# A change to a kernel

A Trainium2 kernel in raw Bass. Each change is traced through the code before it is run; then its result is given, and at the end why.

## The reference

~~~python
import jax
import jax.numpy as jnp
from jax import lax
import numpy as np
D_MODEL = 1024
BATCH = 1
SEQ = 512
DEPTH = 1
CHUNK = 64
EPS = 1e-6
NEG_INF = -1e30
CONV_CH = 512
CONV_K = 31
N_Q_HEADS = 8
N_KV_HEADS = 2
HEAD_DIM = 64
Q_GROUP = N_Q_HEADS // N_KV_HEADS
ATTN_WIDTH = N_Q_HEADS * HEAD_DIM
KV_WIDTH = N_KV_HEADS * HEAD_DIM
WINDOW = 128
WINDOW_CHUNKS = WINDOW // CHUNK
BAND = WINDOW_CHUNKS * CHUNK
N_BRANCH = 2
OFF_CONV = 0
OFF_Q = OFF_CONV + 2 * CONV_CH
OFF_K = OFF_Q + ATTN_WIDTH
OFF_V = OFF_K + KV_WIDTH
OFF_GATE = OFF_V + KV_WIDTH
IN_COLS = OFF_GATE + N_BRANCH * D_MODEL
PEER_HEADS = 8
PEER_NKEYS = 128
PEER_N = PEER_NKEYS * PEER_NKEYS
PEER_QDIM = 256
PEER_HALF = PEER_QDIM // 2
PEER_TOPK = 16
PEER_BLOCK = 128
N_MOD = 6
kernel_name = "hybrid_conv_swa_peer_block"
def rms_norm(x, g):
    x32 = x.astype(jnp.float32)
    y = x32 * lax.rsqrt(jnp.mean(x32 * x32, axis=-1, keepdims=True) + EPS)
    return (y * g.astype(jnp.float32)).astype(x.dtype)
def layer_norm(x, g, b):
    x32 = x.astype(jnp.float32)
    mu = jnp.mean(x32, axis=-1, keepdims=True)
    var = jnp.mean(jnp.square(x32 - mu), axis=-1, keepdims=True)
    y = (x32 - mu) * lax.rsqrt(var + EPS)
    return (y * g.astype(jnp.float32) + b.astype(jnp.float32)).astype(x.dtype)
def alibi_slopes(n):
    return jnp.asarray(2.0 ** (-8.0 * np.arange(1, n + 1) / n), dtype=jnp.float32)
def conformer_conv(a, w_dw, b_dw, ln_g, ln_b, w_pw):
    u = a[..., :CONV_CH] * jax.nn.sigmoid(a[..., CONV_CH:])
    y = lax.conv_general_dilated(
        u, w_dw[:, None, :].astype(u.dtype), window_strides=(1,),
        padding=[(CONV_K - 1, 0)],
        dimension_numbers=("NWC", "WIO", "NWC"), feature_group_count=CONV_CH)
    y = layer_norm(y + b_dw, ln_g, ln_b)
    return jax.nn.silu(y) @ w_pw
def _band(t):
    n_chunks = t.shape[1]
    tp = jnp.pad(t, ((0, 0), (WINDOW_CHUNKS - 1, 0), (0, 0), (0, 0), (0, 0)))
    return jnp.concatenate([tp[:, w:w + n_chunks] for w in range(WINDOW_CHUNKS)], axis=2)
def window_attention(q, k, v, sinks):
    b, s, _ = q.shape
    n_chunks = s // CHUNK
    q = q.reshape(b, n_chunks, CHUNK, N_KV_HEADS, Q_GROUP, HEAD_DIM) * (HEAD_DIM ** -0.5)
    kb = _band(k.reshape(b, n_chunks, CHUNK, N_KV_HEADS, HEAD_DIM))
    vb = _band(v.reshape(b, n_chunks, CHUNK, N_KV_HEADS, HEAD_DIM))
    scores = jnp.einsum("bcqkgd,bcjkd->bkgcqj", q, kb).astype(jnp.float32)
    qi = jnp.arange(CHUNK)[:, None]
    j = jnp.arange(BAND)[None, :]
    dist = jnp.abs(qi + (WINDOW_CHUNKS - 1) * CHUNK - j).astype(jnp.float32)
    valid = (jnp.arange(n_chunks)[:, None] + j // CHUNK - (WINDOW_CHUNKS - 1)) >= 0
    slopes = alibi_slopes(N_Q_HEADS).reshape(N_KV_HEADS, Q_GROUP)
    scores = scores - slopes[:, :, None, None, None] * dist
    scores = jnp.where(valid[:, None, :], scores, NEG_INF)
    sink = sinks.astype(jnp.float32).reshape(N_KV_HEADS, Q_GROUP)[None, :, :, None, None, None]
    m = jnp.maximum(jnp.max(scores, axis=-1, keepdims=True), sink)
    p = jnp.exp(scores - m)
    p = p / (jnp.sum(p, axis=-1, keepdims=True) + jnp.exp(sink - m))
    o = jnp.einsum("bkgcqj,bcjkd->bcqkgd", p.astype(vb.dtype), vb)
    return o.reshape(b, s, ATTN_WIDTH)
def peer(xn, w_pq, sub_keys, u, v):
    b, s, d = xn.shape
    t = b * s
    xf = xn.reshape(t, d)
    q = (xf @ w_pq).reshape(t, PEER_HEADS, 2, PEER_HALF)
    sc = jnp.einsum("thpd,hpnd->thpn", q, sub_keys).astype(jnp.float32)
    vals, idx = lax.top_k(sc, PEER_TOPK)
    cand = (vals[:, :, 0, :, None] + vals[:, :, 1, None, :]).reshape(t, PEER_HEADS, PEER_TOPK * PEER_TOPK)
    cidx = (idx[:, :, 0, :, None] * PEER_NKEYS + idx[:, :, 1, None, :]).reshape(t, PEER_HEADS, PEER_TOPK * PEER_TOPK)
    best, pos = lax.top_k(cand, PEER_TOPK)
    eidx = jnp.take_along_axis(cidx, pos, axis=-1)
    g = jax.nn.softmax(best, axis=-1).astype(xn.dtype)
    n_blk = t // PEER_BLOCK
    eidx = eidx.reshape(n_blk, PEER_BLOCK, PEER_HEADS * PEER_TOPK)
    g = g.reshape(n_blk, PEER_BLOCK, PEER_HEADS * PEER_TOPK)
    xb = xf.reshape(n_blk, PEER_BLOCK, d)
    def block(args):
        xt, it, gt = args
        ue = jnp.take(u, it, axis=0)
        act = jax.nn.gelu(jnp.einsum("td,tkd->tk", xt, ue), approximate=False) * gt
        ve = jnp.take(v, it, axis=0)
        return jnp.einsum("tk,tkd->td", act, ve)
    out = lax.map(block, (xb, eidx, g))
    return out.reshape(b, s, d)
def setup_inputs(seed: int = 0) -> dict:
    key = jax.random.key(seed)
    ks = jax.random.split(key, 24)
    f32 = jnp.float32
    nrm = lambda k, shape, sc: jax.random.normal(k, shape, f32) * sc
    return {
        "x": nrm(ks[0], (BATCH, SEQ, D_MODEL), 1.0),
        "c": nrm(ks[1], (BATCH, D_MODEL), 1.0),
        "w_ada": nrm(ks[2], (DEPTH, D_MODEL, N_MOD * D_MODEL), D_MODEL ** -0.5),
        "b_ada": nrm(ks[3], (DEPTH, N_MOD * D_MODEL), 0.02),
        "g_norm1": 1.0 + nrm(ks[4], (DEPTH, D_MODEL), 0.02),
        "w_in": nrm(ks[5], (DEPTH, D_MODEL, IN_COLS), D_MODEL ** -0.5),
        "w_dw": nrm(ks[6], (DEPTH, CONV_K, CONV_CH), CONV_K ** -0.5),
        "b_dw": nrm(ks[7], (DEPTH, CONV_CH), 0.02),
        "ln_g": 1.0 + nrm(ks[8], (DEPTH, CONV_CH), 0.02),
        "ln_b": nrm(ks[9], (DEPTH, CONV_CH), 0.02),
        "w_conv_out": nrm(ks[10], (DEPTH, CONV_CH, D_MODEL), CONV_CH ** -0.5),
        "w_attn_out": nrm(ks[11], (DEPTH, ATTN_WIDTH, D_MODEL), ATTN_WIDTH ** -0.5),
        "attn_sinks": nrm(ks[12], (DEPTH, N_Q_HEADS), 0.5),
        "w_out": nrm(ks[13], (DEPTH, D_MODEL, D_MODEL), D_MODEL ** -0.5),
        "g_norm2": 1.0 + nrm(ks[14], (DEPTH, D_MODEL), 0.02),
        "w_pq": nrm(ks[15], (DEPTH, D_MODEL, PEER_HEADS * PEER_QDIM), D_MODEL ** -0.5),
        "sub_keys": nrm(ks[16], (DEPTH, PEER_HEADS, 2, PEER_NKEYS, PEER_HALF), PEER_HALF ** -0.5),
        "peer_u": nrm(ks[17], (DEPTH, PEER_N, D_MODEL), D_MODEL ** -0.5),
        "peer_v": nrm(ks[18], (DEPTH, PEER_N, D_MODEL), PEER_TOPK ** -0.5),
        "g_final": 1.0 + nrm(ks[19], (D_MODEL,), 0.02),
    }
def reference(x, c, w_ada, b_ada, g_norm1, w_in, w_dw, b_dw, ln_g, ln_b, w_conv_out, w_attn_out,
              attn_sinks, w_out, g_norm2, w_pq, sub_keys, peer_u, peer_v, g_final):
    cond = jax.nn.silu(c)
    h = x
    for l in range(DEPTH):
        mod = (cond @ w_ada[l] + b_ada[l])[:, None, :]
        shift1, scale1, gate1, shift2, scale2, gate2 = jnp.split(mod, N_MOD, axis=-1)
        n1 = rms_norm(h, g_norm1[l]) * (1 + scale1) + shift1
        z = n1 @ w_in[l]
        branch_a = conformer_conv(z[..., OFF_CONV:OFF_Q], w_dw[l], b_dw[l], ln_g[l], ln_b[l], w_conv_out[l])
        attn = window_attention(z[..., OFF_Q:OFF_K], z[..., OFF_K:OFF_V], z[..., OFF_V:OFF_GATE], attn_sinks[l])
        branch_b = attn @ w_attn_out[l]
        gates = jax.nn.sigmoid(z[..., OFF_GATE:])
        merged = gates[..., :D_MODEL] * branch_a + gates[..., D_MODEL:] * branch_b
        h = h + gate1 * (merged @ w_out[l])
        n2 = rms_norm(h, g_norm2[l]) * (1 + scale2) + shift2
        h = h + gate2 * peer(n2, w_pq[l], sub_keys[l], peer_u[l], peer_v[l])
    return rms_norm(h, g_final)
_drawn_inputs = setup_inputs
def setup_inputs(seed=0):
    import zlib
    import numpy as np
    out = dict(_drawn_inputs(seed))
    spreads = {}
    factors = {'b_ada': 2.745,
     'g_norm1': 5.462,
     'b_dw': 6.081,
     'ln_g': 27.589,
     'ln_b': 27.118,
     'attn_sinks': 8.0,
     'g_norm2': 16.569,
     'g_final': 7.839}
    for name, (base, spread) in spreads.items():
        noise = np.random.default_rng([zlib.crc32(name.encode()), seed]).standard_normal(out[name].shape)
        drawn = base * np.exp(spread * noise) if base else spread * noise
        out[name] = jnp.asarray(drawn.astype(out[name].dtype))
    for name, factor in factors.items():
        out[name] = (out[name] * factor).astype(out[name].dtype)
    return out
~~~

## The kernel

This version passes the check below. Parts that the changes do not touch are left out, as marked.

~~~python
import math
import numpy as np
import concourse.bass as bass
from concourse import mybir
from contextlib import ExitStack
P = 128
D = 1024
T = 512
KT = D // P
# ... lines 10 to 15 stand in the diff
KEYS = 256
PH = 8
NK = 128
TOPK = 16
SLOTS = PH * TOPK
# ... lines 21 to 32 left out
R_CONV, R_GATE, R_PROJ, R_WOUT, R_PQ, ROUNDS = 0, 1, 3, 4, 5, 7
MODS = 6
CAND = 65
N_RMS1 = 0
N_CONV = 1
# ... lines 38 to 44 stand in the diff
N_G2 = N_TOK + 2 * TB + 2
N_LIST = N_G2 + 2
BANKS = 4
def build(nc, stream, wada, wqkv, skT, xT, cols, rows, biasd, identd, puT, pu, pv, gmat, hsave, out):
    f32, f32r, i32, u32 = mybir.dt.float32, mybir.dt.float32r, mybir.dt.int32, mybir.dt.uint32
    ALU, ACT, AX = mybir.AluOpType, mybir.ActivationFunctionType, mybir.AxisListType
    NEG = -3.0e38
    with ExitStack() as ctx:
        def sb(name, shape, dt=f32):
            return ctx.enter_context(nc.sbuf_tensor(name, shape, dt))
        def sem(name):
            return ctx.enter_context(nc.semaphore(name))
        big = sb("big", [P, 4 * D * 4])
        wring = big[:, 0:8 * D].rearrange("p (s j k c) -> p s j k c", s=4, j=2, k=KT)
        hT = big[:, 8 * D:12 * D].rearrange("p (k t) -> p k t", k=KT)
        nT = big[:, 12 * D:16 * D].rearrange("p (k t) -> p k t", k=KT)
# ... lines 61 to 64 left out
        bias = low[:, 2 * D:4 * D].rearrange("p (h k) -> p h k", k=KEYS)
# ... lines 66 to 69 left out
        ones = sb("ones", [P, P])
        eps = sb("eps", [P, 1])
        cond = sb("cond", [P, KT])
        mod = sb("mod", [P, 6 * KT])
        coef = sb("coef", [P, 2, KT])
# ... lines 75 to 77 left out
        attnT = sb("attnT", [P, PAIRS, T])
# ... lines 79 to 102 left out
        gates = front.enter_context(nc.sbuf_tensor("gates", [P, 2 * KT, T], f32))
        PADT = T + TAPS - 1
        WORK = CT * PADT + CT * T + 2 * T + PAIRS * T + T
        W = front.enter_context(nc.sbuf_tensor("work", [P, WORK], f32))
        u = W[:, 0:CT * PADT].rearrange("p (m t) -> p m t", m=CT)
        o0 = CT * PADT
        y = W[:, o0:o0 + CT * T].rearrange("p (m t) -> p m t", m=CT)
        o0 += CT * T
        sg = W[:, o0:o0 + 2 * T].rearrange("p (m t) -> p m t", m=2)
        o0 += 2 * T
        qT = W[:, o0:o0 + PAIRS * T].rearrange("p (m t) -> p m t", m=PAIRS)
# ... lines 114 to 120 stand in the diff
        Vs = sb("Vs", [P, 2, 2, D], f32r)
        b_ada, g1, g2 = colv[:, 0:48], colv[:, 48:56], colv[:, 56:64]
        b_dw, ln_g, ln_b = colv[:, 64:68], colv[:, 68:72], colv[:, 72:76]
        w_dw = colv[:, 76:76 + CT * TAPS].rearrange("p (m k) -> p m k", m=CT)
        ccol = colv[:, 200:208]
# ... lines 126 to 134 left out
        A4 = attnT[:, :, :].rearrange("p m (b h k) -> p m b h k", h=PH, k=TOPK)
# ... lines 136 to 155 left out
        row = big[:, 8 * D:16 * D].rearrange("p (s f) -> p s f", f=D)
        acc = low[:, 0:2 * D].rearrange("p (a d) -> p a d", a=2)
        yout = low[:, 2 * D:4 * D].rearrange("p (a d) -> p a d", a=2)
        graw = att[:, 0:8 * DT].rearrange("p (s h a t) -> p s h a t", s=2, h=PIECES, a=4)
# ... lines 160 to 166 stand in the diff
        late_here = sem("late_here")
        out_done = [sem(f"out_done{e}") for e in range(2)]
        w_here = [sem(f"w_here{s}") for s in range(4)]
        pair_begun = sem("pair_begun")
# ... lines 171 to 174 left out
        tile_done = sem("tile_done")
        bank_free = [sem(f"bank_free{b}") for b in range(BANKS)]
        mod_done = sem("mod_done")
        mod_ready = sem("mod_ready")
        sq_ready, sq_used = sem("sq_ready"), sem("sq_used")
        scaled = sem("scaled")
        n_ready = sem("n_ready")
        gate_done, gate_taken = sem("gate_done"), sem("gate_taken")
        gates_ready = sem("gates_ready")
        s_done, s_biased = sem("s_done"), sem("s_biased")
        nmx_ready, exp_done, p_ready = sem("nmx_ready"), sem("exp_done"), sem("p_ready")
        pt_done, pt_ready = sem("pt_done"), sem("pt_ready")
        o_done, o_ready = sem("o_done"), sem("o_ready")
        dve_step = sem("dve_step")
# ... lines 189 to 194 stand in the diff
        sm_in, sm_exp = sem("sm_in"), sem("sm_exp")
        list_in = sem("list_in")
        xhi_ready, xlo_ready = sem("xhi_ready"), sem("xlo_ready")
        oh_ready, oh_used, g_taken = sem("oh_ready"), sem("oh_used"), sem("g_taken")
# ... lines 199 to 211 left out
        def freed(eng, n):
            eng.wait_ge(bank_free[n % BANKS], n // BANKS + 1)
        block = ctx.enter_context(nc.Block())
        @block.sync
        def _(sp):
            sp.dma_start(colv[:, :], cols).then_inc(small_here, 16)
            def load_round(r, wait):
                for s in range(4):
                    if wait:
                        sp.wait_ge(pair_begun, r * 4 + s - 2)
                    sp.dma_start(wring[:, s, :, :, :].rearrange("p a b c -> p (a b c)"),
                                 stream[bass.ds(r * 4 + s, 1), :, :].rearrange("a p f -> (a p) f")
                                 ).then_inc(w_here[s], 16)
# ... lines 225 to 232 left out
            with sp.Fori(1, 2 * KT // 4) as g:
# ... lines 234 to 236 left out
            with sp.Fori(2 * KT // 4, MODS * KT // 4) as g:
# ... lines 238 to 240 left out
            sp.wait_ge(ada_used, MODS * KT)
            sp.dma_start(bias, biasd).then_inc(late_here, 16)
            sp.dma_start(skw, skT).then_inc(late_here, 16)
            with sp.Fori(1, ROUNDS) as r:
                load_round(r, True)
            for w in range(2 * TB - 4, 2 * TB):
                freed(sp, N_TOK + w)
# ... lines 248 to 257 left out
            with sp.Fori(0, PIECES // PRING) as r:
                for i, k in enumerate((None, 0, 1, 2)):
                    sp.wait_ge(ulo_early, r * 4 + i + 1)
                    load_u(r * 4 + i + 2, i % 2)
                    if k is not None:
# ... lines 263 to 287 left out
            with sp.Fori(0, TURNS - 1) as g:
# ... lines 289 to 298 left out
        def _(pool):
            nc.gpsimd.memset(ones[:, :], 1.0).then_inc(consts, 1)
            nc.gpsimd.memset(eps[:, :], EPS).then_inc(consts, 1)
            nc.gpsimd.memset(u[:, :, 0:TAPS - 1], 0.0).then_inc(consts, 1)
            nc.gpsimd.iota(iotan[:, :], pattern=[[1, NK]], base=0, channel_multiplier=0,
                           allow_small_or_imprecise_dtypes=True).then_inc(consts, 1)
            for k in range(KT):
                pool.wait_ge(xhi_ready, k + 1)
                nc.gpsimd.tensor_tensor(xs[:, 1, k, :], nT[:, k, P:T], xs[:, 0, k, :].bitcast(f32), ALU.subtract
# ... lines 308 to 311 left out
            with pool.Fori(0, PH // 2) as h2:
                for e in range(2):
# ... lines 314 to 321 left out
                    for half, dst in enumerate((isel, jsel)):
                        x = hot[:, half]
                        pstep(nc.gpsimd.tensor_tensor(x, x, vidf[e][:, :, half, :].unsqueeze(2)
                                                      .broadcast_to([P, TB, TOPK, TOPK]), ALU.mult))
                        for w in (8, 4, 2):
                            pstep(nc.gpsimd.tensor_tensor(x[:, :, :, 0:w], x[:, :, :, 0:w], x[:, :, :, w:2 * w],
                                                          ALU.add))
                        i = nc.gpsimd.tensor_tensor(dst[:, :, bass.ds(h, 1), :].rearrange("p b a k -> p b (a k)"),
                                                    x[:, :, :, 0], x[:, :, :, 1], ALU.add)
# ... lines 331 to 339 left out
            with pool.Fori(0, EARLY // 2) as n2:
# ... lines 341 to 357 left out
            with pool.Fori(1, SLOTS // ROWBUF) as group:
                fetch(pu, group * ROWBUF, 0, True)
            with pool.Fori(0, SLOTS // ROWBUF) as group:
                fetch(pv, group * ROWBUF, SLOTS, True)
        @block.tensor
        def _(pe):
            def bank(n):
                if n >= BANKS:
                    pe.wait_ge(bank_free[n % BANKS], n // BANKS)
                return ps[:, n % BANKS, :]
            def column_sums(n, sq0, count):
                o = bank(n)
                for k in range(count):
                    pe.wait_ge(sq_ready, sq0 + k + 1)
                    mm = nc.tensor.matmul(o, ones[:, :], sq[:, (sq0 + k) % 2, :], start=(k == 0), stop=(k == count - 1))
                    mm.then_inc(sq_used if k < count - 1 else tile_done, 1)
# ... lines 374 to 384 stand in the diff
                return mm
            pe.wait_ge(consts, 1)
# ... lines 387 to 397 stand in the diff
                mm = product(bank(N_QKV + j), lambda k: qkvw[:, j, k, :], lambda k: nT[:, k, :])
                mm.then_inc(tile_done, 1)
            o = bank(N_QKV + 5)
            for b in range(TB):
# ... lines 402 to 411 stand in the diff
            def att_scores(a):
# ... lines 413 to 418 stand in the diff
                                          kT[e * HD:(e + 1) * HD, k0:(b + 1) * P], start=True, stop=True)
                mm.then_inc(s_done, 1)
            def gate_tile(a):
                s, j = a % 8 // 2, a % 2
                if j == 0:
                    pe.wait_ge(w_here[s], (a // 8 + R_GATE + 1) * 16)
                if a >= 2:
                    pe.wait_ge(gate_taken, a - 1)
                mm = product(ps[:, 4 + a % 2, :], lambda k: wring[:, s, j, k, :], lambda k: nT[:, k, :], begins=j == 0)
                mm.then_inc(gate_done, 1)
            def att_out(a):
                b, m = divmod(a, PAIRS)
# ... lines 431 to 439 left out
                if a + 2 < TB * PAIRS:
                    att_scores(a + 2)
                if a + 1 < TB * PAIRS:
                    gate_tile(a + 1)
                pe.wait_ge(pt_ready, a + 1)
                if m == 0 and b >= 1:
                    pe.wait_ge(o_ready, b)
# ... lines 447 to 451 left out
                if m == PAIRS - 1:
                    mm.then_inc(o_done, 1)
            att_scores(0)
            att_scores(1)
            gate_tile(0)
# ... lines 457 to 476 stand in the diff
                for j in range(2):
                    mm = product(bank(N_WOUT + 2 * s + j), lambda k: wring[:, s, j, k, :], lambda k: gates[:, k, :],
# ... lines 479 to 492 stand in the diff
                    pe.wait_ge(sc_ready, r * 4 + s + 1)
                    for b in range(TB):
                        for half in range(2):
                            mm = nc.tensor.matmul(
                                ps[:, 4 + b // 2, ((b % 2) * 2 + half) * NK:((b % 2) * 2 + half + 1) * NK],
# ... lines 498 to 501 left out
            for w in range(2 * TB + 2):
                b, half = divmod(w, 2)
                src, b = (hT, b) if b < TB else (nT, 0)
                o = bank(N_TOK + w)
# ... lines 506 to 508 left out
                mm.then_inc(tile_done, 1)
            pe.wait_ge(mod_ready, 4)
            for half in range(2):
                o = bank(N_G2 + half)
                for q in range(4):
                    mm = nc.tensor.matmul(o[:, q * P:(q + 1) * P], ones[:, :], diag[:, 4 * half + q, :],
                                          start=True, stop=True)
                mm.then_inc(tile_done, 1)
            pe.wait_ge(list_in, 1)
            for q, src in enumerate((isel, jsel, gw)):
                o = bank(N_LIST + q)
# ... lines 520 to 522 left out
                mm.then_inc(tile_done, 1)
            for q in range(3):
                freed(pe, N_LIST + q)
            nc.tensor.sem_inc(oh_used, 4)
            def hidden(n, e, early=False):
# ... lines 528 to 532 left out
                for k in range(KT):
                    hi, lo = (Us[:, e, w, k * P:(k + 1) * P] for w in range(2))
                    for a, b in ((hi, 0), (hi, 1), (lo, 0)):
                        mm = nc.tensor.matmul(ps[:, 6 + e, 0:DT], a, xs[:, b, k, :],
                                              start=(k == 0 and a is hi and b == 0), stop=(k == KT - 1 and a is lo))
                mm.then_inc(u_done, 1)
            pe.wait_ge(xlo_ready, KT)
            with pe.Fori(0, PIECES // PRING) as it:
                for i in range(24):
# ... lines 542 to 544 left out
                    for t in range(4):
                        mm = nc.tensor.matmul(ps[:, c, t * P:(t + 1) * P], ohj[:, 4 * c + t, :], ohi[:, 4 * c + t, :],
# ... lines 547 to 550 left out
            def output(o, e, last=False):
                pe.wait_ge(alo_ready, o + (1 + 3))
                pe.wait_ge(vlo_ready, o + (1 + 4))
                for b in range(DB):
                    hi, lo = (As[:, e, w, b * P:(b + 1) * P] for w in range(2))
                    for a, w in ((hi, 0), (hi, 1), (lo, 0)):
                        for half in range(2):
                            mm = nc.tensor.matmul(ps[:, 2 * b + half, :], a, Vs[:, e, w, half * T:(half + 1) * T],
                                                  start=False, stop=(last and a is lo))
# ... lines 560 to 570 left out
            for b in range(2 * DB):
                nc.tensor.matmul(ps[:, b, :], zeros[:, :], gfin[:, 0:T], start=True, stop=False)
            with pe.Fori(0, TURNS - 1) as g:
# ... lines 574 to 576 left out
        def _(act):
# ... lines 578 to 580 left out
            def squares(src, n0, used, count, need):
                for k in range(count):
                    need(k)
                    if k >= 2:
                        act.wait_ge(sq_used, used + k - 1)
                    f(sq[:, (n0 + k) % 2, :], src(k), ACT.Square).then_inc(sq_ready, 1)
            def root(n, count):
                act.wait_ge(tile_done, n + 1)
                f(std, ps[:, n % BANKS, :], ACT.Sqrt, bias=eps[:, 0:1], scale=1.0 / count
                  ).then_inc(bank_free[n % BANKS], 1)
            def modulate(stage, shift0):
                for k in range(KT):
                    act.wait_ge(scaled, stage * KT + k + 1)
                    f(nT[:, k, :], nT[:, k, :], ACT.Identity, scale=coef[:, stage, k:k + 1],
                      bias=mod[:, shift0 + k:shift0 + k + 1]).then_inc(n_ready, 1)
# ... lines 596 to 599 left out
            act.wait_ge(mod_ready, 1)
            modulate(0, 0)
            for m in range(CT):
                n = N_CONV + 2 * m + 1
                act.wait_ge(tile_done, n + 1)
                if m >= 2:
                    freed(act, n - 5)
                f(sg[:, m % 2, :], ps[:, n % BANKS, :], ACT.Sigmoid).then_inc(bank_free[n % BANKS], 1)
            for j in range(6):
                n = N_QKV + j
                act.wait_ge(tile_done, n + 1)
                dst = (qT[:, j, :] if j < 4 else kT[:, :] if j == 4 else
                       vtok[:, :, :].rearrange("p b d -> p (b d)"))
                f(dst, ps[:, n % BANKS, :], ACT.Copy, scale=HD ** -0.5 if j < 4 else 1.0
                  ).then_inc(bank_free[n % BANKS], 1)
            def att_evac(a):
                b = a // PAIRS
                act.wait_ge(pt_done, a + 1)
                s0 = P if b == 0 else 0
                view = lambda t: t.rearrange("p (e k) -> p e k", e=2)[:, :, s0:KEYS]
                f(view(ptsb[:, a % 2, :, :].rearrange("p c q -> p (c q)")), view(PT_B), ACT.Copy).then_inc(pt_ready, 1)
                if a % PAIRS == PAIRS - 1:
# ... lines 622 to 631 stand in the diff
                for e in range(2):
                    f(pexp[:, a % 2, e, c0:KEYS], ssb[:, a % 2, e, c0:KEYS], ACT.Exp, bias=nmx[:, a % 2, e:e + 1],
                      accum_out=rs[:, a % 2, e:e + 1])
# ... lines 635 to 649 stand in the diff
            modulate(1, 3 * KT)
            for k in range(KT):
                act.wait_ge(n_ready, KT + k + 1)
                f(xs[:, 0, k, :], nT[:, k, P:T], ACT.Copy).then_inc(xhi_ready, 1)
            nc.scalar.sem_inc(sc_ready, 1)
            nc.scalar.sem_inc(sc_free, 2)
            with act.Fori(0, PH // 2) as h2:
                h = h2 * 2
                for e in range(2):
                    for half in range(2):
                        n0 = N_PQ + 2 * e + half
                        act.wait_ge(tile_done, h * 2 + n0 + 1)
                        f(qh[:, e, half, :], ps[:, n0 % BANKS, :], ACT.Copy).then_inc(bank_free[n0 % BANKS], 1)
                    act.wait_ge(sc_done, h + e + 1)
                    act.wait_ge(sc_free, h + e + 1)
                    for c in range(2):
                        i = f(sc[:, e, 4 * c:4 * c + 4, :].rearrange("p r n -> p (r n)"), ps[:, 4 + c, :], ACT.Copy)
# ... lines 667 to 669 left out
            for w in range(2 * TB + 2):
                n = N_TOK + w
                act.wait_ge(tile_done, n + 1)
                dst, q = (h_out, w) if w < 2 * TB else (n_tok, w - 2 * TB)
                f(dst[:, q * T:(q + 1) * T], ps[:, n % BANKS, :], ACT.Copy).then_inc(bank_free[n % BANKS], 1)
            for half in range(2):
                n = N_G2 + half
                act.wait_ge(tile_done, n + 1)
                f(g2row[:, half * T:(half + 1) * T], ps[:, n % BANKS, :], ACT.Copy).then_inc(bank_free[n % BANKS], 1)
            for q in range(3):
                n = N_LIST + q
                act.wait_ge(tile_done, n + 1)
                f(lists[:, q, :], ps[:, n % BANKS, 0:DT], ACT.Copy).then_inc(bank_free[n % BANKS], 1)
            def round_u(n, e, g):
                act.wait_ge(u_here[e], g * 16 + 16)
                act.wait_ge(u_done, n + 1)
                f(Us[:, e, 0, :], uraw[:, e, :], ACT.Copy).then_inc(uhi_ready, 1)
# ... lines 687 to 694 left out
            with act.Fori(0, PIECES // PRING) as it:
                for i in range(24):
# ... lines 697 to 703 left out
                    f(piece[:, k, :, i % 8 * 4:i % 8 * 4 + 4].rearrange("p i t -> p t i"),
                      ps[:, c, :].rearrange("p (t i) -> p t i", t=4), ACT.Copy).then_inc(g_taken, 1)
                    if i % 6 == 2:
                        j = i // 6
                        act.wait_ge(u_done, it * 4 + (j + 1 + 2))
                        f(early[:, bass.ds(it * 4 + j, 1), :].rearrange("p a t -> p (a t)"), ps[:, 6 + j % 2, 0:DT],
# ... lines 710 to 715 left out
            def dense_turn(g, last=False):
                for d in range(BODY):
# ... lines 718 to 722 left out
                    if d % 8 != 7:
# ... lines 724 to 727 left out
                        f(gel[:, i % 2, :], ps[:, 6 + i % 2, 0:DT], ACT.Gelu).then_inc(gel_ready, 1)
                    act.wait_ge(v_here[d // 2 % 2], g * (BODY * 4) + (d // 4 + 1) * 16)
                    act.wait_ge(v_done, o + 1)
                    f(Vs[:, d % 2, 0, :], vraw[:, d // 2 % 2, d % 2, :], ACT.Copy).then_inc(vhi_ready, 1)
            with act.Fori(0, TURNS // 2) as g:
# ... lines 733 to 735 left out
            with act.Fori(TURNS // 2, TURNS - 1) as g:
# ... lines 737 to 744 left out
        def _(dve):
            v = nc.vector
            count = [0]
            def step(ins):
                count[0] += 1
# ... lines 750 to 756 stand in the diff
                settled()
                for k in range(KT):
# ... lines 759 to 767 stand in the diff
                    dve.wait_ge(ada_here[k % 4], 16 * (2 * q + k // 4 + 1))
                    if k == 0:
                        i = v.tensor_scalar(macc[:, q, :], aring[:, k % 4, :], cond[:, k:k + 1], None, ALU.mult)
                    else:
                        dve.wait_ge(ada_used, q * KT + k)
                        i = v.scalar_tensor_tensor(macc[:, q, :], aring[:, k % 4, :], cond[:, k:k + 1],
                                                   macc[:, q, :], ALU.mult, ALU.add)
                    if k < KT - 1:
                        i.then_inc(ada_used, 1)
                    else:
# ... lines 778 to 790 stand in the diff
                n = N_CONV + 2 * m
                dve.wait_ge(tile_done, n + 1)
# ... lines 793 to 802 stand in the diff
            def att_norm(a):
                c0 = P if a < PAIRS else 0
                dve.wait_ge(exp_done, a + 1)
                step(v.tensor_tensor(den[:, a % 2, :], rs[:, a % 2, :], es[:, a % 2, :], ALU.add))
                settled()
                step(v.reciprocal(rden[:, a % 2, :], den[:, a % 2, :]))
                settled()
                for e in range(2):
                    i = v.tensor_scalar(pexp[:, a % 2, e, c0:KEYS], pexp[:, a % 2, e, c0:KEYS],
                                        rden[:, a % 2, e:e + 1], None, ALU.mult)
                i.then_inc(p_ready, 1)
            tap_end = [0] * CT
            def conv_tap(k):
                for m in range(CT):
                    if k == 0:
                        i = v.tensor_scalar(y[:, m, :], u[:, m, 0:T], w_dw[:, m, 0:1], b_dw[:, m:m + 1],
                                            ALU.mult, ALU.add)
                    else:
                        dve.wait_ge(dve_step, tap_end[m])
                        i = v.scalar_tensor_tensor(y[:, m, :], u[:, m, k:k + T], w_dw[:, m, k:k + 1], y[:, m, :],
                                                   ALU.mult, ALU.add)
                    if k < TAPS - 1:
                        step(i)
# ... lines 826 to 831 stand in the diff
                S = ps[:, 2 * (a % 2):2 * (a % 2) + 2, :]
                dve.wait_ge(s_done, a + 1)
                if a >= 2:
                    dve.wait_ge(exp_done, a - 1)
                v.tensor_tensor(ssb[:, a % 2, :, c0:KEYS], S[:, :, c0:KEYS], bias[:, 2 * m:2 * m + 2, c0:KEYS],
                                ALU.add).then_inc(s_biased, 1)
                dve.wait_ge(s_biased, a + 1)
                step(v.tensor_reduce(mx[:, a % 2, :], ssb[:, a % 2, :, c0:KEYS], axis=AX.X, op=ALU.max))
                settled()
                step(v.scalar_tensor_tensor(nmx[:, a % 2, :], mx[:, a % 2, :], -1.0, nsink[:, 2 * m:2 * m + 2],
                                            ALU.mult, ALU.min))
                settled()
                v.tensor_tensor(mx[:, a % 2, :], nmx[:, a % 2, :], nsink[:, 2 * m:2 * m + 2], ALU.subtract
# ... lines 845 to 852 stand in the diff
            v.tensor_scalar(rstd, ps[:, N_LN % BANKS, :], 1.0 / (CT * P), None, ALU.mult
                            ).then_inc(bank_free[N_LN % BANKS], 1)
            freed(dve, N_LN)
            for m in range(CT):
                v.tensor_tensor(y[:, m, :], y[:, m, :], rstd, ALU.subtract).then_inc(yc_ready, 1)
            freed(dve, N_LN + 1)
            step(v.reciprocal(rstd, std))
            settled()
            dve.wait_ge(yc_ready, CT)
# ... lines 862 to 877 stand in the diff
                n = N_WOUT + d
                dve.wait_ge(tile_done, n + 1)
                v.scalar_tensor_tensor(hT[:, d, :], ps[:, n % BANKS, :], mod[:, 2 * KT + d:2 * KT + d + 1], hT[:, d, :],
                                       ALU.mult, ALU.add).then_inc(bank_free[n % BANKS], 1)
            for k in range(4, KT):
                freed(dve, N_WOUT + k)
            scale_rows(1)
            step(v.memset(c15, 15))
            base = count[0]
# ... lines 887 to 894 left out
            with dve.Fori(0, PH // 2) as h2:
                h = h2 * 2
                per[0] = 0
                for e in range(2):
# ... lines 899 to 921 left out
                    for s in range(5):
                        na, nb = min(1 << s, TOPK - (1 << s) + 1), TOPK >> s
                        a0 = (1 << s) - 1
                        hstep(v.tensor_tensor(
                            cand[:, :, 16 * s:16 * s + na * nb].rearrange("p t (a b) -> p t a b", a=na),
                            vals[:, :, 0, a0:a0 + na].unsqueeze(3).broadcast_to([P, TB, na, nb]),
                            vals[:, :, 1, 0:nb].unsqueeze(2).broadcast_to([P, TB, na, nb]), ALU.add), h)
# ... lines 929 to 949 left out
                    hstep(v.tensor_scalar(sh, seg, -1.0, 4.0, ALU.mult, ALU.add), h)
# ... lines 951 to 964 left out
            count[0] = base + PH * STEPS
# ... lines 966 to 968 left out
            for k in range(KT):
                i = v.tensor_scalar(diag[:, k, :], ident[:, :], mod[:, 5 * KT + k:5 * KT + k + 1], None, ALU.mult)
            i.then_inc(mod_ready, 1)
            dve.wait_ge(sm_exp, 1)
            gv = gw.rearrange("p b h k -> p (b h) k")
            step(v.tensor_reduce(gsum[:, :], gv, axis=AX.X, op=ALU.add))
            settled()
            step(v.reciprocal(gsum[:, :], gsum[:, :]))
            settled()
            dve.wait_ge(sel_free, PH + 1)
            v.tensor_tensor(gv, gv, gsum[:, :].unsqueeze(2).broadcast_to([P, TB * PH, TOPK]), ALU.mult
                            ).then_inc(list_in, 1)
            v.scalar_tensor_tensor(eidx[:, :], isel[:, 0, :, :].rearrange("p h k -> p (h k)"), float(NK),
                                   jsel[:, 0, :, :].rearrange("p h k -> p (h k)"), ALU.mult, ALU.add
                                   ).then_inc(idx_ready, 1)
            for q in range(3):
                freed(dve, N_LIST + q)
            with dve.Fori(0, DT // 16) as it:
                for c in range(4):
# ... lines 988 to 991 left out
                    for t in range(4):
                        tok = it * 16 + 4 * c + t
                        i = v.tensor_scalar(ohi[:, 4 * c + t, :], iotan[:, :], lists[:, 0, bass.ds(tok, 1)],
                                            lists[:, 2, bass.ds(tok, 1)], ALU.is_equal, ALU.mult)
# ... lines 996 to 1000 left out
            def weigh(g, d):
# ... lines 1002 to 1010 left out
                v.tensor_tensor(ga, ga, graw[:, d // 4 % 2, :, d % 4, :], ALU.mult).then_inc(a_ready, 1)
# ... lines 1012 to 1021 left out
            def dot(g, s):
                dve.wait_ge(row_here[s], (g + 1) * 16)
                v.tensor_tensor_reduce(out=row[:, s, :], in0=row[:, s, :], in1=n_tok, scale=1.0, scalar=0.0,
                                       op0=ALU.mult, op1=ALU.add, accum_out=dot1[:, s:s + 1]).then_inc(row_used, 1)
# ... lines 1026 to 1029 left out
            def add_row(g, s):
                dve.wait_ge(row_here[s], (g + 1) * 16)
                dve.wait_ge(row_used, g * ROWBUF + (s - 1))
                v.scalar_tensor_tensor(acc[:, s % 2, :], row[:, s, :],
                                       act_w[:, bass.ds(g * ROWBUF + (s - SLOTS), 1)],
                                       acc[:, s % 2, :], ALU.mult, ALU.add).then_inc(row_used, 1)
            def dense_turn(g, rows, last=False):
                for d in range(BODY):
# ... lines 1038 to 1044 left out
                    if rows is dot and d % 4 == 3:
                        dots_out(g * 4 + d // 4)
            with dve.Fori(0, TURNS // 2) as g:
                dense_turn(g, dot)
            step(v.memset(acc[:, 0, :], 0.0))
            step(v.memset(acc[:, 1, :], 0.0))
            dve.wait_ge(gelu_ready, 1)
            step(v.tensor_tensor(act_w[:, :], act_w[:, :], gw[:, 0, :, :].rearrange("p h k -> p (h k)"), ALU.mult))
# ... lines 1053 to 1060 left out
            for b in range(TB):
# ... lines 1062 to 1068 left out
                v.tensor_tensor(yout[:, b % 2, :], yout[:, b % 2, :], h_tok[:, b, :], ALU.add).then_inc(y_sum, 1)
# ... lines 1070 to 1124 left out
~~~

## The check

Each version is built for the chip and then run in the instruction-level simulator with its race detector on. The run must end, and the outputs must be finite and agree with the reference within bounds. A version can fail by a data race, a semaphore race, a deadlock, NaN or inf, wrong values, a read of memory that it has not written, or a refusal by the build. The simulator fills memory that was never written with NaN and refuses most reads of bytes that still belong to an earlier tile.

## Change 1, to the kernel above

~~~diff
--- before.py
+++ after.py
@@ -10,6 +10,7 @@
 TB = T // P
 CT = 4
 TAPS = 31
+TAPS_BEFORE = 15
 HEADS = 8
 HD = 64
 PAIRS = HEADS // 2
@@ -38,7 +39,7 @@
 N_QKV = N_CONV + 2 * CT
 N_LN = N_QKV + 6
 N_PROJ = N_LN + 2
-N_WOUT = N_PROJ + 2 * KT
+N_WOUT = N_PROJ + 2 * KT - 4
 N_RMS2 = N_WOUT + KT
 N_PQ = N_RMS2 + 1
 N_TOK = N_PQ + 2 * PH
@@ -114,7 +115,7 @@
         o0 += PAIRS * T
         kT = W[:, o0:o0 + T]
         front.close()
-        macc = gates[:, 0:2 * MODS, :].rearrange("p (q a) t -> p q (a t)", q=MODS)
+        macc = gates[:, 2 * KT - 2 * MODS:2 * KT, :].rearrange("p (q a) t -> p q (a t)", q=MODS)
         xs = sb("xs", [P, 2, KT, DT], f32r)
         As = sb("As", [P, 2, 2, DT], f32r)
         Us = sb("Us", [P, 2, 2, D], f32r)
@@ -160,7 +161,8 @@
         gel = att[:, 8 * DT:10 * DT].rearrange("p (s t) -> p s t", s=2)
         ps = ctx.enter_context(nc.psum_tensor("ps", [P, 8, 512], f32))
         PT_B, O_B = ps[:, 6, :], ps[:, 7, :]
-        MOD = ps[:, 7, 0:6 * KT]
+        MOD = ps[:, 7, 0:MODS * KT]
+        MOD2 = ps[:, 3, KEYS:KEYS + MODS * KT]
         small_here = sem("small_here")
         x_here = sem("x_here")
         qkvw_here = sem("qkvw_here")
@@ -189,6 +191,7 @@
         dve_turn = sem("dve_turn")
         y_ready, yc_ready, yn_ready, silu_ready = sem("y_ready"), sem("yc_ready"), sem("yn_ready"), sem("silu_ready")
         merged = sem("merged")
+        attn_projected, attn_merged = sem("attn_projected"), sem("attn_merged")
         sc_done, sc_ready, sc_free = sem("sc_done"), sem("sc_ready"), sem("sc_free")
         pos_ready, sel_free = sem("pos_ready"), sem("sel_free")
         pool_step = sem("pool_step")
@@ -374,11 +377,13 @@
             def modulation(q):
                 pe.wait_ge(macc_ready, q + 1)
                 for c in range(KT):
-                    mm = nc.tensor.matmul(MOD[:, q * KT + c:q * KT + c + 1], macc[:, q, c * P:(c + 1) * P], ones[:, 0:1],
+                    mm = nc.tensor.matmul((MOD if q < 2 else MOD2)[:, q * KT + c:q * KT + c + 1], macc[:, q, c * P:(c + 1) * P], ones[:, 0:1],
                                           start=True, stop=True)
                 return mm
-            def product(o, lhs, rhs, count=KT, begins=False):
+            def product(o, lhs, rhs, count=KT, begins=False, need=None):
                 for k in range(count):
+                    if need is not None:
+                        pe.wait_ge(n_ready, need + k + 1)
                     mm = nc.tensor.matmul(o, lhs(k), rhs(k), start=(k == 0), stop=(k == count - 1))
                     if begins and k == 0:
                         mm.then_inc(pair_begun, 1)
@@ -387,11 +392,11 @@
             column_sums(N_RMS1, 0, KT)
             modulation(0)
             modulation(1).then_inc(mod_done, 1)
-            pe.wait_ge(n_ready, KT)
             for s in range(4):
                 pe.wait_ge(w_here[s], (R_CONV + 1) * 16)
                 for j in range(2):
-                    mm = product(bank(N_CONV + 2 * s + j), lambda k: wring[:, s, j, k, :], lambda k: nT[:, k, :], begins=j == 0)
+                    mm = product(bank(N_CONV + 2 * s + j), lambda k: wring[:, s, j, k, :], lambda k: nT[:, k, :], begins=j == 0,
+                                 need=0 if s == 0 and j == 0 else None)
                     mm.then_inc(tile_done, 1)
             pe.wait_ge(qkvw_here, 16)
             for j in range(5):
@@ -402,10 +407,6 @@
                 mm = product(o[:, b * P:(b + 1) * P], lambda k: nT[:, k, b * P:(b + 1) * P], lambda k: qkvw[:, 5, k, :])
             mm.then_inc(tile_done, 1)
             pe.wait_ge(mod_ready, 1)
-            for q in range(2, MODS - 1):
-                modulation(q)
-            modulation(MODS - 1).then_inc(mod_done, 1)
-            pe.wait_ge(mod_ready, 3)
             for j in range(2, 6):
                 freed(pe, N_QKV + j)
             pe.wait_ge(late_here, 64)
@@ -413,6 +414,11 @@
                 b, m = divmod(a, PAIRS)
                 if a >= 2:
                     pe.wait_ge(s_biased, a - 1)
+                if a % 2 and a // 2 + 1 in range(2, MODS):
+                    q = a // 2 + 1
+                    mm = modulation(q)
+                    if q == MODS - 1:
+                        mm.then_inc(mod_done, 1)
                 k0, c0 = (0, P) if b == 0 else ((b - 1) * P, 0)
                 for e in range(2):
                     mm = nc.tensor.matmul(ps[:, 2 * (a % 2) + e, c0:KEYS], qT[e * HD:(e + 1) * HD, m, b * P:(b + 1) * P],
@@ -457,20 +463,35 @@
             for a in range(TB * PAIRS):
                 att_out(a)
             pe.wait_ge(s_biased, TB * PAIRS)
+            pe.wait_ge(mod_ready, 2)
             o = bank(N_LN)
             pe.wait_ge(y_ready, CT)
             mm = product(o, lambda k: ones[:, :], lambda k: y[:, k, :], CT)
             mm.then_inc(tile_done, 1)
+            def attn_projection(d):
+                if d == 0:
+                    pe.wait_ge(gate_taken, 2 * KT)
+                    pe.wait_ge(o_ready, TB)
+                if d % 2 == 0:
+                    pe.wait_ge(w_here[d // 2], (R_PROJ + 1) * 16)
+                mm = product(ps[:, 4 + d, :], lambda k: wring[:, d // 2, d % 2, CT + k, :], lambda k: attnT[:, k, :], CT)
+                mm.then_inc(attn_projected, 1)
+            attn_projection(0)
             column_sums(N_LN + 1, KT, CT)
+            for d in range(1, 4):
+                attn_projection(d)
             pe.wait_ge(silu_ready, CT)
             for s in range(4):
-                pe.wait_ge(w_here[s], (R_PROJ + 1) * 16)
+                if s >= 2:
+                    pe.wait_ge(w_here[s], (R_PROJ + 1) * 16)
                 for j in range(2):
-                    n = N_PROJ + 4 * s + 2 * j
+                    d = 2 * s + j
+                    n = N_PROJ + (d if d < 4 else 2 * d - 4)
                     mm = product(bank(n), lambda k: wring[:, s, j, k, :], lambda k: y[:, k, :], CT, begins=j == 0)
                     mm.then_inc(tile_done, 1)
-                    mm = product(bank(n + 1), lambda k: wring[:, s, j, CT + k, :], lambda k: attnT[:, k, :], CT)
-                    mm.then_inc(tile_done, 1)
+                    if d >= 4:
+                        mm = product(bank(n + 1), lambda k: wring[:, s, j, CT + k, :], lambda k: attnT[:, k, :], CT)
+                        mm.then_inc(tile_done, 1)
             pe.wait_ge(merged, KT)
             for s in range(4):
                 pe.wait_ge(w_here[s], (R_WOUT + 1) * 16)
@@ -479,14 +500,14 @@
                                  begins=j == 0)
                     mm.then_inc(tile_done, 1)
             column_sums(N_RMS2, KT + CT, KT)
-            pe.wait_ge(n_ready, 2 * KT)
-            with pe.Fori(0, 2) as r:
+            for r in range(2):
                 for s in range(4):
                     pe.wait_ge(w_here[s], (r + R_PQ + 1) * 16)
                     for j in range(2):
                         n0 = N_PQ + 2 * s + j
                         pe.wait_ge(bank_free[n0 % BANKS], r * 2 + n0 // BANKS)
-                        mm = product(ps[:, n0 % BANKS, :], lambda k: wring[:, s, j, k, :], lambda k: nT[:, k, :], begins=j == 0)
+                        mm = product(ps[:, n0 % BANKS, :], lambda k: wring[:, s, j, k, :], lambda k: nT[:, k, :],
+                                     begins=j == 0, need=KT if r == s == j == 0 else None)
                         mm.then_inc(tile_done, 1)
                     pe.wait_ge(bank_free[(N_PQ + 2 * s) % BANKS], r * 2 + (N_PQ + 2 * s) // BANKS + 1)
                     pe.wait_ge(bank_free[(N_PQ + 2 * s + 1) % BANKS], r * 2 + (N_PQ + 2 * s + 1) // BANKS + 1)
@@ -622,10 +643,11 @@
                     act.wait_ge(o_done, b + 1)
                     f(attnT[:, :, b * P:(b + 1) * P], O_B.rearrange("p (m q) -> p m q", m=PAIRS), ACT.Copy
                       ).then_inc(o_ready, 1)
+            def gate_evac(a):
+                act.wait_ge(gate_done, a + 1)
+                f(gates[:, a, :], ps[:, 4 + a % 2, :], ACT.Copy).then_inc(gate_taken, 1)
             for a in range(TB * PAIRS):
                 c0 = P if a < PAIRS else 0
-                act.wait_ge(gate_done, a + 1)
-                f(gates[:, a, :], ps[:, 4 + a % 2, :], ACT.Copy).then_inc(gate_taken, 1)
                 act.wait_ge(nmx_ready, a + 1)
                 if a >= 2:
                     act.wait_ge(pt_done, a - 1)
@@ -635,15 +657,17 @@
                 f(es[:, a % 2, :], mx[:, a % 2, :], ACT.Exp).then_inc(exp_done, 1)
                 if a >= 1:
                     att_evac(a - 1)
+                    gate_evac(a - 1)
             att_evac(TB * PAIRS - 1)
-            act.wait_ge(gate_taken, TB * PAIRS)
-            for j in range(4):
-                f(gates[:, 4 * j:4 * j + 4, :], gates[:, 4 * j:4 * j + 4, :], ACT.Sigmoid).then_inc(gates_ready, 1)
+            gate_evac(TB * PAIRS - 1)
             squares(lambda k: y[:, k, :], KT, KT - 1, CT, lambda k: act.wait_ge(yc_ready, k + 1))
             root(N_LN + 1, CT * P)
             for m in range(CT):
                 act.wait_ge(yn_ready, m + 1)
                 f(y[:, m, :], y[:, m, :], ACT.Silu, scale=ln_g[:, m:m + 1], bias=ln_b[:, m:m + 1]).then_inc(silu_ready, 1)
+            act.wait_ge(gate_taken, TB * PAIRS)
+            for j in (0, 2, 1, 3):
+                f(gates[:, 4 * j:4 * j + 4, :], gates[:, 4 * j:4 * j + 4, :], ACT.Sigmoid).then_inc(gates_ready, 1)
             squares(lambda k: hT[:, k, :], KT + CT, KT + CT - 2, KT, lambda k: freed(act, N_WOUT + k))
             root(N_RMS2, D)
             act.wait_ge(mod_ready, 3)
@@ -750,7 +774,7 @@
                 ins.then_inc(dve_step, 1)
             def settled():
                 dve.wait_ge(dve_step, count[0])
-            def scale_rows(stage):
+            def scale_rows(stage, between=None):
                 n = N_RMS2 if stage else N_RMS1
                 freed(dve, n)
                 step(v.reciprocal(rstd, std))
@@ -759,9 +783,11 @@
                     if stage and k == 0:
                         dve.wait_ge(gate_done, 2 * KT)
                     v.tensor_tensor(nT[:, k, :], hT[:, k, :], rstd, ALU.mult).then_inc(scaled, 1)
+                    if between and k == 3:
+                        between()
             def take_mod(done, c0, c1):
                 dve.wait_ge(mod_done, done)
-                return v.tensor_tensor(mod[:, c0:c1], MOD[:, c0:c1], b_ada[:, c0:c1], ALU.add)
+                return v.tensor_tensor(mod[:, c0:c1], (MOD if done == 1 else MOD2)[:, c0:c1], b_ada[:, c0:c1], ALU.add)
             dve.wait_ge(cond_ready, 1)
             def modulation(q):
                 for k in range(KT):
@@ -778,13 +804,15 @@
                         i.then_inc(macc_ready, 1)
                         dve.wait_ge(macc_ready, q + 1)
                         v.sem_inc(ada_used, 1)
+            def first_coefficients():
+                step(take_mod(1, 0, 2 * KT))
+                settled()
+                v.scalar_tensor_tensor(coef[:, 0, :], mod[:, KT:2 * KT], 1.0, g1, ALU.add, ALU.mult
+                                       ).then_inc(mod_ready, 1)
             modulation(0)
+            modulation(1)
             dve.wait_ge(x_here, 16)
-            scale_rows(0)
-            modulation(1)
-            step(take_mod(1, 0, 2 * KT))
-            settled()
-            v.scalar_tensor_tensor(coef[:, 0, :], mod[:, KT:2 * KT], 1.0, g1, ALU.add, ALU.mult).then_inc(mod_ready, 1)
+            scale_rows(0, first_coefficients)
             dve.wait_ge(consts, 4)
             for m in range(CT):
                 modulation(m + 2)
@@ -793,10 +821,6 @@
                 freed(dve, n + 1)
                 v.tensor_tensor(u[:, m, TAPS - 1:PADT], ps[:, n % BANKS, :], sg[:, m % 2, :], ALU.mult
                                 ).then_inc(bank_free[n % BANKS], 1)
-            take_mod(2, 2 * KT, 6 * KT).then_inc(mod_ready, 1)
-            dve.wait_ge(mod_ready, 2)
-            v.scalar_tensor_tensor(coef[:, 1, :], mod[:, 4 * KT:5 * KT], 1.0, g2, ALU.add, ALU.mult
-                                   ).then_inc(mod_ready, 1)
             dve.wait_ge(late_here, 64)
             step(v.tensor_scalar(nsink[:, :], rowv[:, 0:HEADS], -1.0, None, ALU.mult))
             settled()
@@ -826,6 +850,8 @@
                         tap_end[m] = count[0]
                     else:
                         i.then_inc(y_ready, 1)
+            for k in range(TAPS_BEFORE):
+                conv_tap(k)
             for a in range(TB * PAIRS):
                 m = a % PAIRS
                 c0 = P if a < PAIRS else 0
@@ -845,8 +871,13 @@
                                 ).then_inc(nmx_ready, 1)
                 if a >= 1:
                     att_norm(a - 1)
-                for k in range(2 * a, min(2 * a + 2, TAPS)):
-                    conv_tap(k)
+                if a < TAPS - TAPS_BEFORE:
+                    conv_tap(TAPS_BEFORE + a)
+                if a == TB * PAIRS - 1:
+                    take_mod(2, 2 * KT, 6 * KT).then_inc(mod_ready, 1)
+                    dve.wait_ge(mod_ready, 2)
+                    v.scalar_tensor_tensor(coef[:, 1, :], mod[:, 4 * KT:5 * KT], 1.0, g2, ALU.add, ALU.mult
+                                           ).then_inc(mod_ready, 1)
             att_norm(TB * PAIRS - 1)
             dve.wait_ge(y_ready, CT)
             dve.wait_ge(tile_done, N_LN + 1)
@@ -862,16 +893,23 @@
             for m in range(CT):
                 v.tensor_tensor(y[:, m, :], y[:, m, :], rstd, ALU.mult).then_inc(yn_ready, 1)
             for d in range(KT):
-                n = N_PROJ + 2 * d
-                if d == 0:
-                    dve.wait_ge(gates_ready, 4)
-                dve.wait_ge(tile_done, n + 2)
+                n = N_PROJ + (d if d < 4 else 2 * d - 4)
+                if d % 4 == 0:
+                    dve.wait_ge(gates_ready, 2 * (d // 4) + 2)
+                if d < 4:
+                    dve.wait_ge(attn_projected, d + 1)
+                dve.wait_ge(tile_done, n + (1 if d < 4 else 2))
                 v.tensor_tensor(gates[:, d, :], ps[:, n % BANKS, :], gates[:, d, :], ALU.mult
                                 ).then_inc(bank_free[n % BANKS], 1)
-                v.tensor_tensor(gates[:, KT + d, :], ps[:, (n + 1) % BANKS, :], gates[:, KT + d, :], ALU.mult
-                                ).then_inc(bank_free[(n + 1) % BANKS], 1)
+                if d < 4:
+                    v.tensor_tensor(gates[:, KT + d, :], ps[:, 4 + d, :], gates[:, KT + d, :], ALU.mult
+                                    ).then_inc(attn_merged, 1)
+                    dve.wait_ge(attn_merged, d + 1)
+                else:
+                    v.tensor_tensor(gates[:, KT + d, :], ps[:, (n + 1) % BANKS, :], gates[:, KT + d, :], ALU.mult
+                                    ).then_inc(bank_free[(n + 1) % BANKS], 1)
+                    freed(dve, n + 1)
                 freed(dve, n)
-                freed(dve, n + 1)
                 v.tensor_tensor(gates[:, d, :], gates[:, d, :], gates[:, KT + d, :], ALU.add).then_inc(merged, 1)
             dve.wait_ge(mod_ready, 2)
             for d in range(KT):
~~~

### Trace

1. The diff in order.
- `TAPS_BEFORE = 15`; `N_WOUT` drops by 4.
- `macc` moves to gates tiles 4..15.
- `MOD2` is bank 3, columns 256..303.
- New semaphores `attn_projected` and `attn_merged`.
- PE modulation picks `MOD` or `MOD2`; `product` gains `need`. The n_ready 8 wait becomes per-chunk waits.
- Modulations 2..5 move into `att_scores`.
- Attention projections 0..3 use banks 4..7; projection tiles are renumbered.
- The PQ loop becomes a Python range.
- ACT: `gate_evac` moves after `att_evac`; the sigmoids go after Silu in order 0,2,1,3.
- DVE: `first_coefficients` runs inside `scale_rows(0)`, taps 0..14 run before attention, and the second `take_mod` runs at a=15. The merge follows the new tiles.

2. Is `macc` overwritten by gates before PE reads it? Slice q is tiles 4+2q and 5+2q: q=2 has 8,9 and q=5 has 14,15. `a % 2 and a // 2 + 1 in range(2, MODS)` gives a=3→q=2, 5→3, 7→4, 9→5, and a=1 or a=11 none. `att_out(7)` issues `att_scores(9)` before `gate_tile(8)`, and the tensor engine completes matmuls in program order. So gate_done 9, which `gate_evac(8)` awaits, implies all four modulations have read. Tiles 4..7 held q=0,1, read before the conv round. Whether an omitted line aliases tiles 12..15 early cannot be seen. `aring` needs 8 tiles, so it does not fit in those four, and the bias load's wait on `ada_used, MODS * KT` suggests it shares memory with `low`.

3. Does `MOD2` in bank 3 collide with DVE? The skill's PSUM page warns that any two engines in one bank and quadrant collide. Odd scores use banks 2 and 3. The modulation follows `pe.wait_ge(s_biased, a - 1)`: at a=3, s_biased is 2, so the DVE read of scores 1 is over; at a=9 it is 8, covering scores 7. Later DVE reads await s_done from matmuls issued after the modulation.

4. Do later scores destroy the MOD2 data? Scores 11, 13 and 15 with start=True write columns 0..255 only. Per the PSUM page, start clears bits over the bank, not data, and each modulation column is a single matmul that needs no bits. `take_mod(2, 2 * KT, 6 * KT)` reads columns 16..47, all written by q=2..5.

5. The reading side: DVE at a=15 has passed s_done 16, so no score matmul remains. The next PE writer of bank 3 is tile N_LN=15, behind s_biased 16 and `pe.wait_ge(mod_ready, 2)`, which take_mod itself raises. DVE needs mod_done 2, raised in `att_scores(9)`. There is no cycle. Coef 1 waits for mod_ready 2, and ACT waits for 3.

6. The first coefficients: DVE does modulation 0 and 1, so macc_ready is 2. PE finishes column sums and both modulations without DVE help beyond that, raising mod_done to 1. `scale_rows(0)` does k=0..3, then take_mod, `settled()`, coef, mod_ready 1, then k=4..7. ACT modulates k after scaled k+1. PE's first product waits n_ready 1..8 chunk by chunk, and the seven after it run later with n_ready at 8. Bank 7 is rewritten only after PE's retained mod_ready 1 wait.

7. Taps 0..14 now precede `s_done`. Did that wait order the u writes against tap 0? The VectorE page says draining alone does not make a same-engine read-after-write safe. The u writes raise only bank_free. After them DVE issues `step(v.tensor_scalar(nsink...` and `settled()`. The queue is strict FIFO, so waiting on a later instruction's completion covers the four u writes. The attention code relies on the same form of order where only the second `pexp` multiply raises p_ready. The pad columns are covered by `dve.wait_ge(consts, 4)`. Taps then run 0..14 plus 15+a for a=0..15, ending at 30, each once, with tap_end waits between taps of one m. y_ready reaches 4.

8. Can the attention loop deadlock with the late gate evacuation? `gate_tile(a+1)` in `att_out(a)` needs gate_taken a, hence `gate_evac(a-1)` in ACT trip a.
- a=1: ACT needs nmx_ready 2, pt_done 1 from `att_out(0)`, and gate_done 1. All are issued earlier.
- a=4: `att_evac(3)` also needs o_done 1, raised at the end of `att_out(3)`, before `att_out(4)` asks.
- a=14: `gate_tile(15)` needs gate_taken 14, from trip 14; the final `gate_evac(15)` then has gate_done 16.
PE's pt_ready a+1 needs ACT trip a+1, hence nmx for a+1, whose scores were issued in `att_out(a-1)`. The order holds.

9. Attention projections: banks 4 and 5 are free by gate_taken 16, bank 6 by pt_ready 16 in `att_out(15)`, bank 7 by o_ready 4. Weights: round 3 slots 0 and 1 load at pair_begun 10 and 11. Conv plus gates give 12, so both arrive. Slot 2 needs 12; slot 3 needs 13, given by projection s=0. Round 4 slot 0 loads at 14 and slot 1 at 15, after every attention read of those slots.

10. Tile numbers: N_PROJ=17. d=0..3 take 17..20; d=4..7 take 21/22, 23/24, 25/26, 27/28; N_WOUT=29. Emission order matches, so tile_done n+1 or n+2 is right. Bank 1 for tile 17 needs 4 frees (1,5,9,13); tile 21 needs a fifth, from DVE d=0. Tile 20 needs bank 0 at 5, the fifth being tile 16, freed by `root`. The shift by 4 preserves residues: N_PQ=38 needs bank 2 at 9, and tiles 2..34 give 9.

11. Merge: gates_ready 2 covers tiles 0..3 and 8..11, and 4 covers the rest. The sum waits for `attn_merged` d+1 and `freed(dve, n)`, or for both frees. Reuse of banks 4..7 comes after PE's merged 8. Silu no longer waits on the sigmoids and PE's silu_ready wait comes first, so no cycle appears. The sigmoid's reads sit behind gate_taken 16.

12. PQ: r=0,1 as integers give w_here (r+6)*16 and the same bank_free sums. `need=KT` gives n_ready 9..16 in the first product, and all later ones follow. The unseen score lines at 498 to 501 must accept an integer r; `bass.ds` already appears with integers in `load_round`, through `load_row`-style constant calls. Correction: only `load_round` is printed, and its constant-round call is not in view, so this stays a small build risk.

13. Weighing: no printed ordering is missing. The riskiest new access is the parked MOD2 result in bank 3, read at a=15; `pe.wait_ge(mod_ready, 2)` closes its far end and the s_biased wait its near end. The early taps come next, closed by `settled()` after nsink. What remains is hidden aliasing of gates tiles 12..15. The forecast is a pass.

Verdict before the run: it passes the check (chance of passing: 87 in 100).

### Result

The version passed the check.

## Why change 1 passed

A near version gave wrong values:

~~~text
output 0 (1, 512, 1024): relative error 1.416e+00 (under 2e-2 is asked for); farthest at (0, 392, 619): 4.626923561096191 for -86.65091705322266
~~~

From that version to this one:

~~~diff
--- before.py
+++ after.py
@@ -116,5 +116,5 @@
         kT = W[:, o0:o0 + T]
         front.close()
-        macc = gates[:, 0:2 * MODS, :].rearrange("p (q a) t -> p q (a t)", q=MODS)
+        macc = gates[:, 2 * KT - 2 * MODS:2 * KT, :].rearrange("p (q a) t -> p q (a t)", q=MODS)
         xs = sb("xs", [P, 2, KT, DT], f32r)
         As = sb("As", [P, 2, 2, DT], f32r)
@@ -415,6 +415,6 @@
                 if a >= 2:
                     pe.wait_ge(s_biased, a - 1)
-                if a % 2 and a > TB * PAIRS - 2 * (MODS - 2):
-                    q = MODS - 1 - (TB * PAIRS - 1 - a) // 2
+                if a % 2 and a // 2 + 1 in range(2, MODS):
+                    q = a // 2 + 1
                     mm = modulation(q)
                     if q == MODS - 1:
@@ -644,8 +644,9 @@
                     f(attnT[:, :, b * P:(b + 1) * P], O_B.rearrange("p (m q) -> p m q", m=PAIRS), ACT.Copy
                       ).then_inc(o_ready, 1)
+            def gate_evac(a):
+                act.wait_ge(gate_done, a + 1)
+                f(gates[:, a, :], ps[:, 4 + a % 2, :], ACT.Copy).then_inc(gate_taken, 1)
             for a in range(TB * PAIRS):
                 c0 = P if a < PAIRS else 0
-                act.wait_ge(gate_done, a + 1)
-                f(gates[:, a, :], ps[:, 4 + a % 2, :], ACT.Copy).then_inc(gate_taken, 1)
                 act.wait_ge(nmx_ready, a + 1)
                 if a >= 2:
@@ -657,5 +658,7 @@
                 if a >= 1:
                     att_evac(a - 1)
+                    gate_evac(a - 1)
             att_evac(TB * PAIRS - 1)
+            gate_evac(TB * PAIRS - 1)
             squares(lambda k: y[:, k, :], KT, KT - 1, CT, lambda k: act.wait_ge(yc_ready, k + 1))
             root(N_LN + 1, CT * P)
~~~

The riskiest place is `macc`, which shares the bytes of `gates` while ACT fills gate tiles during attention. The rule comes from the code: PE must read each slice before ACT writes those tiles.

Here slices q = 2..5 lie in tiles 8..15. `q = a // 2 + 1` reads them at a = 3, 5, 7, 9. The last is in `att_scores(9)`, issued by `att_out(7)` ahead of `gate_tile(8)`. Matmuls complete in program order (tensor-engine page), so `gate_done` 9 covers all four reads.

In the near version slices 2..5 lay in tiles 4..11 and were read at a = 9, 11, 13, 15. By then PE had passed `gate_taken` 6, 8, 10 and 12, which means tiles up to 5, 7, 9 and 11 already held gate values. PE multiplied gate data into gate1, shift2, scale2 and gate2. The accesses are semaphore-ordered, which fits finite wrong values (relative error 1.416) and no race message.

By recount, either the moved `macc` or the earlier q schedule alone would avoid the overwrite; neither half was run alone (not run).

On a chip. No chip run of this version is shown, and a pass in the simulator leaves that open.

The trace in hindsight. The forecast was right. Step 2 decided it: the last modulation read precedes `gate_tile(8)`, the first gate tile on those bytes.

False: step 12, "through `load_row`-style constant calls". No `load_row` is printed; the helper is `load_round`, and its integer call is left out. The step half withdraws this itself.

Step 4 names only scores 11, 13 and 15; scores 3, 5, 7 and 9 also follow the first MOD2 write, which `att_scores(3)` issues ahead of its own score matmuls, and the column argument covers them too.

The counts in steps 8 to 10 recompute. Left-out lines or guesses carried the `aring` remark and early aliasing in step 2, and the integer `r` in step 12. For the tested run, the pass settles those doubts.

To carry over. When work that reads a buffer is deferred into a loop that also refills the aliased bytes, compare for each slice the trip of its read with the trip of the first overwrite. Semaphores can order the two the wrong way round without any race being reported.
